# A change to a kernel

A Trainium2 kernel in raw Bass. Each change is traced through the code before it is run; then its result is given, and at the end why.

## The inputs

From the reference program:

~~~python
D_MODEL = 1024
BATCH = 1
SEQ = 512
DEPTH = 1
HEAD_DIM = 64
N_HEADS_A = 8
N_KV_A = 2
N_HEADS_B = 8
N_KV_B = 2
WIDTH_A = N_HEADS_A * HEAD_DIM
WIDTH_B = N_HEADS_B * HEAD_DIM
MIX_WIDTH = WIDTH_A + WIDTH_B
Q_BLOCK = 128
WINDOW = 128
GRID_W = 64
ROPE_THETA = 10000.0
EPS = 1e-6
D_FF = ((8 * D_MODEL + 3 * 256 - 1) // (3 * 256)) * 256
IN_COLS = (N_HEADS_A + 2 * N_KV_A + N_HEADS_B + 2 * N_KV_B) * HEAD_DIM
SPLITS = tuple(int(s) for s in np.cumsum([WIDTH_A, N_KV_A * HEAD_DIM, N_KV_A * HEAD_DIM,
                                           WIDTH_B, N_KV_B * HEAD_DIM])[:])
PLE_DIM = 256
D_POOL = D_MODEL // 2
POOL_WINDOWS = (2, 4, 8, 16)
N_POOL_GROUPS = len(POOL_WINDOWS)
POOL_GROUP_DIM = D_POOL // N_POOL_GROUPS
SB_HEADS = 8
SB_HEAD_DIM = 64
D_SB = SB_HEADS * SB_HEAD_DIM
D_FF_2 = ((8 * D_MODEL // 3 + 255) // 256) * 256
D_IN = D_POOL + 3 * D_SB + 2 * D_MODEL
RMS_EPS = 1e-6
_drawn_inputs = setup_inputs
def setup_inputs(seed=0):
    out = dict(first_inputs(seed))
    for name, value in second_inputs(seed + 1).items():
        if name != "x":
            out[name + "_2"] = value
    return out
def setup_inputs(seed=0):
    import zlib
    import numpy as np
    out = dict(_drawn_inputs(seed))
    spreads = {}
    factors = {'sink_b': 8.0,
     'norm_mix_2': 7.882,
     'pool_scale_2': 8.0,
     'norm_ffn_2': 19.236,
     'norm_ple_2': 64.0,
     'norm_final_2': 7.431,
     'p_2': 3.765,
     'w_ple_gate_2': 5.641,
     'w_ple_proj_2': 3.772}
    for name, (base, spread) in spreads.items():
        noise = np.random.default_rng([zlib.crc32(name.encode()), seed]).standard_normal(out[name].shape)
        drawn = base * np.exp(spread * noise) if base else spread * noise
        out[name] = __import__('jax').numpy.asarray(drawn.astype(out[name].dtype))
    for name, factor in factors.items():
        out[name] = (out[name] * factor).astype(out[name].dtype)
    return out
~~~

## The kernel

This version passes the check below. Parts that the changes do not touch are left out, as marked.

~~~python
D = 1024
S = 512
P = 128
KD = D // P
FF = 2816
KF = FF // P
HD = 64
NH = 8
NB = S // P
EPS = 1e-6
SCALE = HD ** -0.5
POOL_WINDOWS = (2, 4, 8, 16)
PADW = 16
# ... lines 14 to 41 left out
G_SINK = G_QN + 4
G_COLS = G_SINK + NH
C_ID, C_ONE, C_TRI, C_NEG1, C_SMASK = (P * i for i in range(5))
C_INVC = 5 * P
C1_AT = C_INVC + 4 * PADW
C_HONE, C_MASK = C1_AT, C1_AT + 2 * P
C_COSA, C_SINA, C_COSB, C_SINB = (C1_AT + 4 * P + S * i for i in range(4))
C_COLS = C_SINB + S
SINK_AT = 3 * P
ORDER1 = [5, 4, 0, 10, 1, 2, 6, 3, 7, 8, 9, 11]
LATE1 = 9
LATE_ROPE, LATE_TR, LATE_V = {9: 4, 10: 13}, 23, 25
V1 = [5, 11]
NORMED = [4, 0, 1, 2, 3]
ROPED = [c for c in ORDER1 if c not in V1]
# ... lines 57 to 59 left out
STEPS = [(0, 2 * c + n, b, 0, NB) for c in range(NH // 2) for b in range(NB) for n in range(2)] + [
    (1, 2 * c + n, b, max(b - 1, 0), min(b + 2, NB)) for c in range(NH // 2) for b in range(NB) for n in range(2)]
def build(nc, xT, pT, weights, gains, consts, outT):
# ... lines 63 to 70 left out
    with ctx:
        def sb(name, shape, dt=f32, stack=ctx):
            return stack.enter_context(nc.sbuf_tensor(name, shape, dt))
# ... lines 74 to 80 left out
        with ExitStack() as attention:
            sb("w_hi_first", [P, 2, RAW], stack=attention)
            PT3 = sb("PT3", [P, NB, S], stack=attention)
# ... lines 84 to 92 left out
        ident = sb("ident", [P, P])
        ones = sb("ones", [P, P])
        gain = sb("gain", [P, G_COLS])
        stat = sb("stat", [P, 5, NB])
# ... lines 97 to 104 left out
        sqsum = sb("sqsum", [P, S])
        with ExitStack() as shared:
            diag = sb("diag", [P, NB, P], stack=shared)
        factors_sb = sb("factors_sb", [P, S])
        with ExitStack() as lowpart:
            h_lo = sb("h_lo", [P, KD, S], f32r, lowpart)
# ... lines 111 to 113 left out
        h_hi = sb("h_hi", [P, KD, S], f32r)
        with ExitStack() as st:
# ... lines 116 to 120 left out
            QA = sb("QA", [P, NH // 2, S], stack=st)
            QB = sb("QB", [P, NH // 2, S], stack=st)
            KA = sb("KA", [P, 2, S], stack=st)
            KB = sb("KB", [P, 2, S], stack=st)
            prob = sb("prob", [P, 3, S], stack=st)
            VA = sb("VA", [P, NB, P], stack=st)
            VB = sb("VB", [P, NB, P], stack=st)
            with ExitStack() as st2:
                c1 = sb("c1", [P, C_COLS - C1_AT], stack=st2)
            sb("c1_head", [P, C_COSA - C1_AT], stack=st)
            sb("c1_tables", [P, 4 * S], stack=st)
            PT = sb("PT", [P, 2, NB, S], stack=st)
            ysq = sb("ysq", [P, 2, S], stack=st)
            rt = sb("rt", [P, 5, S], stack=st)
# ... lines 135 to 142 left out
        with ExitStack() as st:
            with ExitStack() as st2:
                Q2 = sb("Q2", [P, 4, S], stack=st2)
                K2 = sb("K2", [P, 4, S], stack=st2)
                V2 = sb("V2", [P, NB, S], stack=st2)
# ... lines 148 to 161 left out
            GB = sb("GB", [P, KD, S], stack=st)
            UP = sb("UP", [P, 4, S], stack=st)
            inv_count = sb("inv_count", [P, 4 * PADW], stack=st)
            c2 = sb("c2", [P, 4 * P], f32r, st)
        with ExitStack() as st:
# ... lines 167 to 173 stand in the diff
        gate_ready = sem("gate_ready")
        hi_ready, lo_ready = sem("hi_ready"), sem("lo_ready")
        first_landed = [sem(f"first_landed{q}") for q in range(4)]
        first_hi, first_lo = sem("first_hi"), sem("first_lo")
        wq_landed, wq_hi_ready, wq_lo_ready = (sem(n) for n in ("wq_landed", "wq_hi_ready", "wq_lo_ready"))
        pool_done, pool_out = sem("pool_done"), sem("pool_out")
        group_done = sem("group_done")
        evac_act, evac_dve = sem("evac_act"), sem("evac_dve")
        x_landed = [sem(f"x_landed{i}") for i in range(5)]
        gain_landed, c0_landed, c1_landed, c2_landed, p_landed = (
# ... lines 184 to 192 stand in the diff
                             "pt_ready", "av_done", "ot_ready"))
        z_done, ln_done, sp_ready, sp_masked, cum_done, a_done, av2_done, ob_ready = (
            sem(n) for n in ("z_done", "ln_done", "sp_ready", "sp_masked", "cum_done", "a_done", "av2_done", "ob_ready"))
        c2_ready, sp_hi, sp_lo = sem("c2_ready"), sem("sp_hi"), sem("sp_lo")
        v2tr_done, v2_ready = sem("v2tr_done"), sem("v2_ready")
# ... lines 198 to 223 left out
        class Norm:
            def __init__(self, n, kind, before):
                self.n, self.before = n, before
# ... lines 227 to 243 left out
        n_group_a.r_bank = n_group_a.ss_bank = n_mix_pre.r_bank = n_mix_pre.ss_bank = SIDE_BANK
# ... lines 245 to 275 left out
                USED += [GROUP[phase, j + per - 1] for j in range(0, n, per)]
        assert len(USED) == N_UNITS
        block = ctx.enter_context(nc.Block())
        PT_slots = [PT[:, 0, :, :], PT[:, 1, :, :], w_raw[2][:, :].rearrange("p (k s) -> p k s", k=NB), PT3[:, :, :]]
# ... lines 280 to 285 stand in the diff
            return 4 + (s + 1) % 2
        def out_bank(c):
            return 6 if c < 7 else 5
        def roped_upto(j):
            return sum(c not in V1 for c in ORDER1[:j + 1])
# ... lines 291 to 342 left out
        def _(pool):
            def sum_squares(nm):
                if nm.before is not None:
                    pool.wait_ge(*nm.before.total(1))
                nc.gpsimd.memset(sqsum[:, :], 0.0).then_inc(nm.summed.sem, 1)
                for j in range(nm.sums - 1):
                    pool.wait_ge(*nm.squares(j + 1))
                    pool.wait_ge(*nm.summed(j + 1))
                    nc.gpsimd.tensor_tensor(sqsum[:, :], sqsum[:, :], sq[:, j % 2, :], ALU.add
                                            ).then_inc(nm.summed.sem, 1)
            def zero_masked(t):
                for at in (0, 512, 896, 1024):
                    v = t[:, at:at + P]
                    last = nc.gpsimd.affine_select(out=v, in_=v, compare_op=ALU.is_gt, fill=0.0, base=0,
# ... lines 357 to 363 stand in the diff
                pool.wait_ge(sp_ready, h + 1)
                zero_masked(E2[:, h % 2, :]).then_inc(sp_masked, 1)
            for nm in norms[7:]:
                sum_squares(nm)
        @block.tensor
        def _(pe):
            def mm(out, lhsT, rhs, start=True, stop=True, loose=False):
                return nc.tensor.matmul(out, lhsT, rhs, start=start, stop=stop, skip_group_check=loose)
            def three(bank, slot, t, hi, lo, start, stop):
                whi = (wp_hi if slot is None else w_hi[slot])[:, t * P:(t + 1) * P]
                wlo = (wp_lo if slot is None else w_lo[slot])[:, t * P:(t + 1) * P]
                mm(ps[:, bank, :], whi, hi, start, False)
                mm(ps[:, bank, :], whi, lo, False, False)
                return mm(ps[:, bank, :], wlo, hi, False, stop)
# ... lines 378 to 381 left out
            def group(slot, t0, ks, bank, hi, lo, start=True, stop=True, ready=None, hooks={}):
                for n, k in enumerate(ks):
                    if n in hooks:
                        hooks[n]()
                    if ready is not None:
# ... lines 387 to 390 left out
            def first_units(phase, u, units, ks, hi, lo, readies, before={}, per=2):
                for n, (k, ready) in enumerate(zip(ks, readies)):
                    if n in before:
                        before[n]()
# ... lines 395 to 407 left out
            def parts_of(count):
                return [count(k + 1) for k in KS]
            def unit(phase, u, j0, nchunks, ks, hi, lo, after=None, hooks={}):
                pe.wait_ge(lo_ready, u)
                for c in range(nchunks):
                    wait_bank(phase, j0 + c)
                    group(u % SLOTS, c * len(ks), ks, BANK[phase, j0 + c], hi, lo, hooks=hooks.get(j0 + c, {}))
                    if after:
                        after(j0 + c)
            def total(nm):
                if nm.before is None:
                    pe.wait_ge(c0_landed, 32)
                for src, ready, n in ((sqsum[:, :], nm.summed, nm.n), (sq[:, (nm.n - 1) % 2, :], nm.squares, nm.n)):
                    pe.wait_ge(*ready(n))
                    for b in range(NB):
                        last = mm(ps[:, nm.ss_bank, b:b + 1], src[:, b * P:(b + 1) * P], ones[:, 0:1],
                                  ready is nm.summed and b == 0, True, loose=True)
                last.then_inc(nm.total.sem, 1)
            def wide_total(nm):
                pe.wait_ge(*nm.summed(nm.sums))
# ... lines 428 to 433 stand in the diff
                    pe.wait_ge(*nm.before.factor_used)
                for b in range(NB):
                    last = spread(ps[:, nm.r_bank, b * P:(b + 1) * P], b)
                last.then_inc(nm.factor.sem, 1)
            KS = range(KD)
            def item(j):
                c = ORDER1[j]
                if c in V1:
                    pe.wait_ge(evac_act, EVAC["in1", j][1])
                    for b in range(NB):
                        last = nc.tensor.transpose(ps[:, vee_bank(j), b * P:(b + 1) * P],
                                                   y_of(j)[:, b * P:(b + 1) * P], ident[:, :])
                    last.then_inc(vtr_done, 1)
                    return
                if c in NORMED:
                    n = NORMED.index(c)
                    if n:
                        pe.wait_ge(hvar_ready, n)
# ... lines 452 to 462 stand in the diff
                kind, h, b, k0, k1 = STEPS[2 * t]
                c = h // 2
                if t >= 2:
                    pe.wait_ge(exp_done, 2 * t - 2)
                else:
                    pe.wait_ge(evac_act, EVAC["in1", 10 + t][1])
# ... lines 469 to 474 stand in the diff
                    pe.wait_ge(v_ready, 2)
                q, k = (QA, KA) if kind == 0 else (QB, KB)
                w = (k1 - k0) * P
                at = SINK_AT - w if kind else 0
                if kind:
                    pe.wait_ge(sink_ready, 2 * (t - 16) + 2)
                for n in range(2):
                    r = slice(HD * n, HD * n + HD)
                    last = mm(ps[:, (2 * t + n) % 4, at:at + w], q[r, c, b * P:(b + 1) * P],
                              k[r, (c // 2 + n) % 2, k0 * P:k1 * P], True, kind == 0, loose=True)
                if kind:
                    for n in range(2):
                        bank = (2 * t + n) % 4
                        if b:
                            last = mm(ps[:, bank, at:at + P], ident_r[:, :], mask_r[:, 0, :], False, True, loose=True)
                        if b + 1 < NB:
                            last = mm(ps[:, bank, at + w - P:at + w], ident_r[:, :], mask_r[:, 1, :], False, True,
                                      loose=True)
                last.then_inc(s_done, 1)
            first_units("in1", 0, 1, KS, h_hi, h_lo, parts_of(n_mix_pre.lo))
            def beside(j):
                if j == 2:
                    total(n_mix_pre)
                if j == 3:
# ... lines 499 to 506 stand in the diff
                    if c:
                        pe.wait_ge(ot_ready, c)
                    else:
                        pe.wait_ge(hvar_ready, len(NORMED))
                    pe.wait_ge(pt_ready, 8 * (c + 1))
                order = ([(kb, 0, NB) for kb in range(NB)] if 2 * c < NH else
                         [(1, 0, 3), (0, 0, 2), (2, 1, 4), (3, 2, 4)])
                kb, q0, q1 = order[n]
                for g in (2 * c, 2 * c + 1):
                    r, v, kv = HD * (g % 2), (VA if g < NH else VB), (g % NH) // 4
                    part = mm(ps[r:r + HD, out_bank(c), q0 * P:q1 * P], v[:, kb, kv * HD:(kv + 1) * HD],
                              PT_slots[g % 4][:, kb, q0 * P:q1 * P], n == 0, n == len(order) - 1, loose=True)
# ... lines 519 to 521 left out
            for s, (kind, h, b, k0, k1) in enumerate(STEPS):
                if s and s % 2 == 0:
                    scores(s // 2 + 1)
# ... lines 525 to 531 left out
                for kb in range(k0, k1):
                    last = nc.tensor.transpose(ps[:, tr_bank(s), (kb - k0) * P:(kb - k0 + 1) * P],
                                               prob[:, s % 3, (kb - k0) * P:(kb - k0 + 1) * P], ident[:, :])
                last.then_inc(tr_done, 1)
                if s == 0:
                    scores(1)
# ... lines 538 to 547 left out
            first_units("out1", U_OUT1, 2, KS, h_hi, h_lo,
                        [nm.lo(k + 1) for nm in (n_group_a, n_group_b) for k in range(4)],
                        {1: total_group_b, 2: lambda: factor(n_group_b)})
            for u in range(2, UNITS_OUT1):
                unit("out1", U_OUT1 + u, 2 * u, 2, KS, h_hi, h_lo)
# ... lines 553 to 558 left out
            def ple_late(j):
                pe.wait_ge(wl_lo_ready, 1)
                wait_bank("plel", j)
                for k in range(2):
                    whi, wlo = (wl[:, j, part, k * P:(k + 1) * P] for part in range(2))
                    bank = ps[:, BANK["plel", j], :]
                    mm(bank, whi, p_hi[:, k, :], k == 0, False)
                    mm(bank, whi, p_lo[:, k, :], False, False)
                    last = mm(bank, wlo, p_hi[:, k, :], False, k == 1)
                last.then_inc(group_done, 1)
            def ffn(phase, down, u_ff, u_down, nm, mids0, wide):
                if wide:
                    first_units(phase, u_ff, 2, KS, h_hi, h_lo, parts_of(nm.lo), {KD - 1: lambda: wide_total(nm)})
                else:
                    first_units(phase, u_ff, 1, KS, h_hi, h_lo, parts_of(nm.lo))
                    unit(phase, u_ff + 1, 2, 2, KS, h_hi, h_lo, hooks={2: {3: lambda: wide_total(nm)}})
                for u in range(2, UNITS_FF):
                    unit(phase, u_ff + u, 2 * u, 2, KS, h_hi, h_lo)
# ... lines 577 to 594 left out
            def vee(i):
# ... lines 596 to 598 left out
                for b in range(NB):
                    last = nc.tensor.transpose(ps[:, 4 + i % 2, b * P:(b + 1) * P],
                                               hf[:, i % 2, b * P:(b + 1) * P], ident[:, :])
                last.then_inc(v2tr_done, 1)
            first_units("in2", U_IN2, 2, KS, h_hi, h_lo, parts_of(n_mix2.lo), {KD - 1: lambda: wide_total(n_mix2)})
            for u in range(2, 8):
                unit("in2", U_IN2 + u, 2 * u, 2, KS, h_hi, h_lo,
                     after=lambda j: vee(j - 9) if 9 <= j < 13 else None)
            def pool_map(i, bank):
# ... lines 608 to 610 left out
                mm(ps[:, bank, :], wq_hi[:, wt], pl_hi[:, i, :], True, False)
                mm(ps[:, bank, :], wq_hi[:, wt], pl_lo[:, i, :], False, False)
                mm(ps[:, bank, :], wq_lo[:, wt], pl_hi[:, i, :], False, True).then_inc(pool_done, 1)
# ... lines 614 to 637 left out
            def cumulate(h):
# ... lines 639 to 647 left out
                for kb in range(NB):
                    last = mm(Z[:, ZAT[kb]:ZAT[kb] + P], c2[:, 3 * P:4 * P], c2[:, 2 * P:3 * P], False, True,
                              loose=True)
# ... lines 651 to 678 left out
            first_units("out2", U_OUT2, 1, KS, m_hi, m_lo, parts_of(Count(m_lo_ready)))
            for u in range(1, UNITS_OUT2):
                unit("out2", U_OUT2 + u, 2 * u, 2, KS, m_hi, m_lo)
            ffn("ff2", "down2", U_FF2, U_DOWN2, n_ffn2, KF, False)
            first_units("pleg", U_PLEG, 1, KS, h_hi, h_lo, parts_of(n_ple.lo))
            for u in range(1, 4):
                unit("pleg", U_PLEG + u, 2 * u, 2 if u < 3 else 1, KS, h_hi, h_lo,
                     hooks={2: {3: lambda: wide_total(n_ple)}})
            def final_part(i, src):
                for b in (2 * i, 2 * i + 1):
                    last = mm(ps[:, SUM_BANKS[i], b:b + 1], src[:, b * P:(b + 1) * P], ones[:, 0:1],
                              src is sums and b == 2 * i, True, loose=True)
# ... lines 691 to 699 left out
            for i in range(2):
                bank = ps[:, GATE_BANKS[i], half_of(i)]
                for k in KS:
                    t = slice((KD + k) * P, (KD + k + 1) * P)
                    mm(bank, w_hi[slot][:, t], h_hi[:, k, half_of(i)], k == 0, False)
                    mm(bank, w_hi[slot][:, t], h_lo[:, k, half_of(i)], False, False)
                    last = mm(bank, w_lo[slot][:, t], h_hi[:, k, half_of(i)], False, k == KD - 1)
                last.then_inc(half_done, 1)
            sums, square = sqsum[:, :], sq[:, 1, :]
# ... lines 709 to 717 left out
        def _(act):
            n_self = [0]
            def link(ins):
                n_self[0] += 1
                ins.then_inc(act_self, 1)
                act.wait_ge(act_self, n_self[0])
            def af(out, in_, func, **kw):
                return nc.scalar.activation(out, in_, func, **kw)
            def split(u):
                slot, width = u % SLOTS, tiles_of(u)
                act.wait_ge(*landed(u))
                af(w_hi[slot][:, 0:width * P], w_raw[slot][:, 0:width * P], ACT.Copy).then_inc(hi_ready, 1)
# ... lines 730 to 735 left out
            def guess(nm):
                act.wait_ge(*nm.var(1))
                link(af(stat[:, 1, :], stat[:, 0, :], ACT.Ln))
                af(stat[:, 2, :], stat[:, 1, :], ACT.Exp, scale=-0.5).then_inc(nm.guess.sem, 1)
            def high_one(nm, dst, k, n0):
                act.wait_ge(*nm.f32(k + 1))
                af(dst[:, n0 + k, :], hf[:, k % 2, :], ACT.Copy).then_inc(nm.hi.sem, 1)
            def high(nm, dst, n0=0):
                for k in range(nm.n):
                    high_one(nm, dst, k, n0)
            def late_part(nm, name, k):
                af(h_hi[:, k, :], X[:, k, :], ACT.Copy, scale=gcol(name, k)).then_inc(nm.hi.sem, 1)
                square(nm, k, X[:, k, :])
            def wide_guess(nm):
                act.wait_ge(*nm.var(1))
                link(af(hf[:, 1, :], hf[:, 0, :], ACT.Ln, scale=-2.0))
                af(hf[:, 1, :], hf[:, 1, :], ACT.Exp, scale=-0.5).then_inc(nm.guess.sem, 1)
            tables(LN_EXP)
            act.dma_start(gain[:, :], gains[:, :]).then_inc(gain_landed, 16)
            act.dma_start(ident[:, :], consts[:, C_ID:C_ID + P]).then_inc(c0_landed, 16)
            act.dma_start(ones[:, :], consts[:, C_ONE:C_ONE + P]).then_inc(c0_landed, 16)
            act.wait_ge(gain_landed, 16)
            for k in range(KD):
                if k < 2 or k % 2 == 0:
                    act.wait_ge(x_landed[k if k < 2 else k // 2 + 1], 16)
                af(h_hi[:, k, :], X[:, k, :], ACT.Copy, scale=gcol("norm_mix_pre", k)).then_inc(n_mix_pre.hi.sem, 1)
                if k % 2 == 0:
                    act.wait_ge(first_landed[k // 2], 16)
                    af(quarter(w_hi[0], k // 2), quarter(w_raw[0], k // 2), ACT.Copy).then_inc(first_hi, 1)
                if k == 0:
                    act.dma_start(c1[:, :], consts[:, C1_AT:]).then_inc(c1_landed, 16)
# ... lines 767 to 772 left out
            af(p_hi[:, :, :], hf[:, :, :], ACT.Copy).then_inc(p_hi_ready, 1)
            def vee_block(j, b):
                c = ORDER1[j]
                v = af((VA if c == 5 else VB)[:, b, :], ps[:, vee_bank(j), b * P:(b + 1) * P], ACT.Copy,
                       scale=stat[:, 3, b:b + 1])
                if b == NB - 1:
                    v.then_inc(v_ready, 1)
            def finish(j):
                c = ORDER1[j]
                if c in V1:
                    act.wait_ge(vtr_done, V1.index(c) + 1)
                    act.wait_ge(*n_mix_pre.root(1))
                    for b in range(NB):
# ... lines 786 to 793 stand in the diff
                    k = KA if c == 4 else KB
                    act.wait_ge(roped, ROPED.index(c) + 1)
                    for i in range(2):
                        last = af(k[HD * (1 - i):HD * (2 - i), 1, :], k[HD * i:HD * i + HD, 0, :], ACT.Copy)
                    last.then_inc(keys_ready, 1)
            act.wait_ge(c0_landed, 32)
            act.wait_ge(c1_landed, 16)
            af(ident_r[:, :], ident[:, :], ACT.Copy).then_inc(masks_ready, 1)
            af(mask_r[:, :, :], c1[:, C_MASK - C1_AT:C_MASK - C1_AT + 2 * P].rearrange("p (m c) -> p m c", m=2),
               ACT.Copy).then_inc(masks_ready, 1)
            def evacuate(j):
                c = ORDER1[j]
                act.wait_ge(group_done, GROUP["in1", j])
                if j == LATE1:
                    act.wait_ge(p_lo_ready, 1)
                if c in NORMED:
                    n = NORMED.index(c)
                    if n >= 2:
                        act.wait_ge(hsum_done, n - 1)
                    af(ysq[:, n % 2, :], ps[:, BANK["in1", j], :], ACT.Square).then_inc(ysq_ready, 1)
                af(y_of(j), ps[:, BANK["in1", j], :], ACT.Copy).then_inc(evac_act, 1)
# ... lines 815 to 820 stand in the diff
                if j == 1:
                    split(2)
                if j == 2:
                    guess(n_mix_pre)
                    finish(0)
# ... lines 826 to 833 stand in the diff
                act.wait_ge(tr_done, s + 1)
                if c >= 2 and s % 8 == 0:
                    act.wait_ge(av_done, c - 1)
                n = k1 - k0
                af(PT_slots[(2 * c + s % 2) % 4][:, k0:k1, b * P:(b + 1) * P],
                   ps[:, tr_bank(s), 0:n * P].rearrange("p (b c) -> p b c", b=n), ACT.Copy).then_inc(pt_ready, 1)
            def copy_out(c):
                act.wait_ge(av_done, c + 1)
                af(OT[:, c, :], ps[:, out_bank(c), :], ACT.Copy).then_inc(ot_ready, 1)
# ... lines 843 to 845 left out
            for s, (kind, h, b, k0, k1) in enumerate(STEPS):
# ... lines 847 to 850 left out
                at = SINK_AT + 1 - w if kind else 0
                af(prob[:, s % 3, 0:w], ps[:, s % 4, at:at + w], ACT.Exp, bias=nmax[:, s:s + 1],
# ... lines 853 to 861 left out
                if LATE_V <= s < LATE_V + NB:
# ... lines 863 to 867 left out
                if NORM_A_STEP + 10 <= s < NORM_A_STEP + 14:
                    high_one(n_group_a, h_hi, s - (NORM_A_STEP + 10), 0)
# ... lines 870 to 878 left out
            high(n_group_b, h_hi, 4)
            split(U_OUT1 + 2)
            act.wait_ge(wp_landed, 16)
            af(wp_hi[:, 0:RAW // 2], wp_raw[:, 0:RAW // 2], ACT.Copy).then_inc(wp_hi_ready, 1)
            af(wl[:, :, 0, :], wp_raw[:, RAW // 2:RAW].rearrange("p (c x) -> p c x", c=4), ACT.Copy
               ).then_inc(wp_hi_ready, 1)
            for j in range(KD):
                act.wait_ge(group_done, GROUP["out1", j])
                square(n_mix_post, j, ps[:, j % 4, :])
                af(F1[:, j, :], ps[:, j % 4, :], ACT.Copy).then_inc(evac_act, 1)
# ... lines 889 to 891 left out
            def ple_out(phase, j):
                act.wait_ge(group_done, GROUP[phase, j])
                af(PP[:, j + 4 * (phase == "plel"), :], ps[:, BANK[phase, j], :], ACT.Copy).then_inc(evac_act, 1)
# ... lines 895 to 904 left out
            def ffn(phase, u_ff, mids0, nm, wide):
                for i in range(KF // 2):
# ... lines 907 to 911 left out
                    for c in range(2):
                        act.wait_ge(prod_ready, mids0 + 2 * i + 1 + c)
                        af(mid_hi[:, 2 * i + c, :], hf[:, c, :], ACT.Copy).then_inc(prod_hi, 1)
# ... lines 915 to 923 left out
            def down1(j):
                square(n_ffn_post, j, ps[:, j % 2, :])
                af(F[:, j, :], ps[:, j % 2, :], ACT.Copy).then_inc(evac_act, 1)
# ... lines 927 to 940 left out
            def finish_vee(i):
                act.wait_ge(v2tr_done, i + 1)
                af(V2[:, :, i * P:(i + 1) * P], ps[:, 4 + i % 2, :].rearrange("p (b c) -> p b c", b=NB),
                   ACT.Copy).then_inc(v2_ready, 1)
            for u in range(2, 8):
                split(U_IN2 + u + 2)
                if u == 3:
                    act.wait_ge(wq_landed, 16)
                    af(wq_hi[:, :], wq_raw[:, :], ACT.Copy).then_inc(wq_hi_ready, 1)
                if u == 2:
                    act.wait_ge(c2_landed, 32)
                    af(c2[:, 0:3 * P], E2[:, 0, 0:3 * P], ACT.Copy).then_inc(c2_ready, 1)
                    af(c2[:, 3 * P:4 * P], ident[:, :], ACT.Copy).then_inc(c2_ready, 1)
# ... lines 954 to 957 left out
            def copy_ob(c):
                act.wait_ge(av2_done, c + 1)
                af(OB[:, c, :], ps[:, 7, :], ACT.Copy).then_inc(ob_ready, 1)
            def pl_high(i):
                act.wait_ge(pooled, i + 1)
                af(pl_hi[:, i, :], UP[:, i, :], ACT.Copy).then_inc(pl_hi_ready, 1)
# ... lines 964 to 967 left out
            def ya_high(i):
                act.wait_ge(pool_out, i + 1)
                act.wait_ge(group_done, GROUP["in2", 31])
                af(h_hi[:, i, :], UP[:, i, :], ACT.Copy).then_inc(ya_hi, 1)
            act.wait_ge(c2_ready, 2)
            for i in range(NH // 2):
# ... lines 974 to 976 left out
                for n in range(2):
# ... lines 978 to 980 left out
                    af(e, e, ACT.Ln, bias=1.0).then_inc(ln_done, 1)
                for n in range(2):
                    act.wait_ge(sp_masked, 2 * i + n + 1)
                    af(E2_hi[:, n, :], E2[:, n, :], ACT.Copy).then_inc(sp_hi, 1)
# ... lines 985 to 987 left out
                af(A2[:, 0, :], Z2[0], ACT.Exp).then_inc(a_done, 1)
                act.wait_ge(cum_done, 2 * i + 2)
                af(A2[:, 1, :], Z2[1], ACT.Exp).then_inc(a_done, 1)
# ... lines 991 to 994 left out
            def yb_high(i):
                act.wait_ge(ob_ready, i + 1)
                act.wait_ge(group_done, GROUP["in2", 31])
                af(h_hi[:, 4 + i, :], OB[:, i, :], ACT.Copy).then_inc(yb_hi, 1)
# ... lines 999 to 1010 left out
            for j in range(KD):
                act.wait_ge(merged, j + 1)
                af(m_hi[:, j, :], GB[:, j, :], ACT.Copy).then_inc(m_hi_ready, 1)
# ... lines 1014 to 1047 left out
            def half_guess(i):
                b = slice(2 * i, 2 * i + 2)
                act.wait_ge(*n_final.var(i + 1))
                link(af(stat[:, 1, b], stat[:, 0, b], ACT.Ln))
                af(stat[:, 2, b], stat[:, 1, b], ACT.Exp, scale=-0.5).then_inc(n_final.guess.sem, 1)
# ... lines 1053 to 1065 left out
        def _(dve):
# ... lines 1067 to 1071 left out
            def link(ins):
                dve.wait_ge(dve_self, mark(ins))
            def tt(out, a, b, op):
                return nc.vector.tensor_tensor(out, a, b, op)
            def ts(out, a, s1, op0, s2=None, op1=None):
                return (nc.vector.tensor_scalar(out, a, s1, s2, op0, op1) if op1 is not None
                        else nc.vector.tensor_scalar(out, a, s1, None, op0))
            def stt(out, a, s, b, op0, op1):
                return nc.vector.scalar_tensor_tensor(out=out, in0=a, scalar=s, in1=b, op0=op0, op1=op1)
# ... lines 1081 to 1087 left out
            def refine(out, v, r0):
                link(stt(out, v, -0.5, r0, ALU.mult, ALU.mult))
                link(tt(out, out, r0, ALU.mult))
                return stt(out, out, 1.5, r0, ALU.add, ALU.mult)
            def variance(nm, width=D):
                dve.wait_ge(*nm.total(1))
                ts(stat[:, 0, :], ps[:, nm.ss_bank, 0:NB], 1.0 / width, ALU.mult, EPS, ALU.add
                   ).then_inc(nm.var.sem, 1)
            def wide_factors(nm):
                dve.wait_ge(*nm.total(1))
                ts(hf[:, 0, :], ps[:, nm.ss_bank, :], -0.5 / D, ALU.mult, -0.5 * EPS, ALU.add).then_inc(nm.var.sem, 1)
                dve.wait_ge(*nm.guess(1))
                link(tt(hf[:, 0, :], hf[:, 0, :], hf[:, 1, :], ALU.mult))
                link(tt(hf[:, 0, :], hf[:, 0, :], hf[:, 1, :], ALU.mult))
                stt(factors_sb[:, :], hf[:, 0, :], 1.5, hf[:, 1, :], ALU.add, ALU.mult).then_inc(nm.f32.sem, 1)
                dve.wait_ge(*nm.f32(1))
            def factors(nm):
                dve.wait_ge(*nm.guess(1))
                refine(stat[:, 3, :], stat[:, 0, :], stat[:, 2, :]).then_inc(nm.root.sem, 1)
            def apply_one(nm, src, name, dst_hi, dst_lo, k, n0):
                if k < nm.n:
# ... lines 1109 to 1112 left out
                    stt(hf[:, k % 2, :], src[:, k, :], gcol(name, k), ps[:, nm.r_bank, :], ALU.mult, ALU.mult
# ... lines 1114 to 1121 left out
            def late_low(nm, name, k):
                dve.wait_ge(*nm.hi(k + 1))
                stt(h_lo[:, k, :], X[:, k, :], gcol(name, k), h_hi[:, k, :].bitcast(f32), ALU.mult, ALU.subtract
                    ).then_inc(nm.lo.sem, 1)
            def scaled(bank, out, scale=None):
                if scale is None:
                    return tt(out, bank, factors_sb[:, :], ALU.mult)
                return stt(out, bank, scale, factors_sb[:, :], ALU.mult, ALU.mult)
            def apply_post(nm, f, name, added, late, late_name, u_split):
                dve.wait_ge(*nm.factor(1))
                for k in range(KD + 1):
                    if k < KD:
# ... lines 1134 to 1136 left out
                        stt(step, f[:, k, :], gcol(name, k), ps[:, R_BANK, :], ALU.mult, ALU.mult
# ... lines 1138 to 1140 left out
                    if k < KD:
                        dve.wait_ge(*nm.f32(k + 1))
                        tt(X[:, k, :], X[:, k, :], step, ALU.add).then_inc(x_new[0], 1)
# ... lines 1144 to 1150 left out
                        ).then_inc(first_lo, 1)
            split(1)
            dve.wait_ge(p_hi_ready, 1)
            low(p_lo[:, :, :], hf[:, :, :], p_hi[:, :, :]).then_inc(p_lo_ready, 1)
            split(2)
# ... lines 1156 to 1164 stand in the diff
                dve.wait_ge(*n_mix_pre.factor(1))
                for at in (C_COSB - C1_AT, C_SINB - C1_AT):
                    last = tt(c1[:, at:at + S], c1[:, at:at + S], ps[:, SIDE_BANK, :], ALU.mult)
                last.then_inc(n_mix_pre.f32.sem, 1)
# ... lines 1169 to 1174 stand in the diff
                    return
                normed, key = c in NORMED, c in (4, 10)
                cos, sin = (at - C1_AT for at in ((C_COSA, C_SINA) if normed else (C_COSB, C_SINB)))
# ... lines 1178 to 1205 stand in the diff
                if part == 0:
                    dve.wait_ge(evac_act, EVAC["in1", j][1])
                    late_marks[j] = mark(swapped(crossed, y_of(j)))
                elif part == 1:
                    stt(straight, y_of(j), SCALE, c1[:, C_COSB - C1_AT:C_COSB - C1_AT + S], ALU.mult, ALU.mult)
                elif part == 2:
                    dve.wait_ge(dve_self, late_marks[j])
                    late_marks[j] = mark(stt(crossed, crossed, SCALE, c1[:, C_SINB - C1_AT:C_SINB - C1_AT + S],
                                             ALU.mult, ALU.mult))
                else:
                    dve.wait_ge(dve_self, late_marks[j])
# ... lines 1217 to 1224 stand in the diff
                    split(j // 2 + 2)
                if j == 2:
                    scale_tables()
            def negmax(s):
# ... lines 1229 to 1232 left out
                at, end = (SINK_AT - (k1 - k0) * P, SINK_AT + 1) if kind else (0, S)
                nc.vector.tensor_reduce(nmax[:, s:s + 1], ps[:, s % 4, at:end], AX.X, ALU.max,
# ... lines 1235 to 1238 left out
            for s, (kind, h, b, k0, k1) in enumerate(STEPS):
                w = (k1 - k0) * P
                dve.wait_ge(exp_done, s + 1)
                if s + 4 < 64 and STEPS[s + 4][0]:
                    at = G_SINK + STEPS[s + 4][1]
                    nc.vector.tensor_copy(ps[:, s % 4, SINK_AT:SINK_AT + 1], gain[:, at:at + 1]).then_inc(sink_ready, 1)
                link(nc.vector.reciprocal(rden[:, s:s + 1], den[:, s:s + 1]))
                ts(prob[:, s % 3, 0:w], prob[:, s % 3, 0:w], rden[:, s:s + 1], ALU.mult).then_inc(pn_ready, 1)
                negmax(s + 2)
                for j, at in LATE_ROPE.items():
                    for part in range(4):
                        if s == at + 2 * part:
# ... lines 1251 to 1255 left out
                if NORM_A_STEP + 9 <= s < NORM_A_STEP + 14:
                    apply_one(n_group_a, OT[:, 0:4, :], "group_norm_a", h_hi, h_lo, s - (NORM_A_STEP + 9), 0)
            variance(n_group_b, 4 * P)
            factors(n_group_b)
            apply(n_group_b, OT[:, 4:8, :], "group_norm_b", h_hi, h_lo, 4)
# ... lines 1261 to 1271 left out
            def ffn(phase, u_ff, mids0, nm, wide):
                wide_factors(nm)
                for i in range(KF // 2):
# ... lines 1275 to 1281 left out
                    for c in range(2):
# ... lines 1283 to 1288 left out
                        tt(hf[:, c, :], hf[:, c, :], sq[:, c, :], ALU.mult).then_inc(prod_ready, 1)
# ... lines 1290 to 1300 left out
            def chunk2(j):
# ... lines 1302 to 1304 left out
                dst = (K2[:, j, :] if j < 4 else Q2[:, j - 4, :] if j < 8 else hf[:, j % 2, :] if j < 12 else
                       UP[:, j - 12, :] if j < 16 else (GA if j < 24 else GB)[:, j % 8, :])
                scaled(ps[:, BANK["in2", j], :], dst, SCALE if 4 <= j < 8 else None).then_inc(evac_dve, 1)
# ... lines 1308 to 1317 left out
            def pool_group(g):
# ... lines 1319 to 1322 left out
                while step < w:
                    dst = hf[:, n % 2, :]
                    nc.vector.tensor_copy(dst[:, 0:step], src[:, 0:step])
                    link(tt(dst[:, step:S], src[:, step:S], src[:, 0:S - step], ALU.add))
                    src, step, n = dst, 2 * step, n + 1
                tmp = hf[:, n % 2, 0:PADW]
                link(tt(tmp, src[:, 0:PADW], inv_count[:, g * PADW:(g + 1) * PADW], ALU.mult))
                tt(u[:, 0:PADW], tmp, u[:, 0:PADW], ALU.subtract)
                stt(u[:, PADW:S], src[:, PADW:S], 1.0 / w, u[:, PADW:S], ALU.mult, ALU.subtract
# ... lines 1332 to 1336 left out
            def softplus(h):
                dve.wait_ge(ln_done, h + 1)
                e = E2[:, h % 2, :]
                stt(e, Z2[h % 2], 0.0, e, ALU.max, ALU.add).then_inc(sp_ready, 1)
# ... lines 1341 to 1358 left out
            for j in range(4):
                dve.wait_ge(ya_hi, j + 1)
                low(h_lo[:, j, :], UP[:, j, :], h_hi[:, j, :]).then_inc(ya_lo, 1)
            for i in range(4):
                dve.wait_ge(yb_hi, i + 1)
                low(h_lo[:, 4 + i, :], OB[:, i, :], h_hi[:, 4 + i, :]).then_inc(yb_lo, 1)
            for j in range(KD):
                dve.wait_ge(sig_ready, j // 2 + 1)
                dve.wait_ge(group_done, GROUP["bra", j])
                tt(GA[:, j, :], GA[:, j, :], ps[:, j % 4, :], ALU.mult).then_inc(evac_dve, 1)
                if j % 4 == 3:
                    split(U_BRA + j // 4 + 2)
            for j in range(KD):
                dve.wait_ge(sig_ready, 4 + j // 2 + 1)
                dve.wait_ge(group_done, GROUP["brb", j])
                tt(GB[:, j, :], GB[:, j, :], ps[:, j % 4, :], ALU.mult).then_inc(evac_dve, 1)
                dve.wait_ge(evac_dve, EVAC["brb", j][1])
                tt(GB[:, j, :], GB[:, j, :], GA[:, j, :], ALU.add).then_inc(merged, 1)
# ... lines 1377 to 1380 left out
            for j in range(KD):
                dve.wait_ge(group_done, GROUP["out2", j])
                tt(X[:, j, :], X[:, j, :], ps[:, j % 4, :], ALU.add).then_inc(evac_dve, 1)
# ... lines 1384 to 1389 left out
            for j in range(KD):
# ... lines 1391 to 1393 left out
                tt(X[:, j, :], X[:, j, :], ps[:, j % 2, :], ALU.add).then_inc(evac_dve, 1)
# ... lines 1395 to 1403 left out
            def gate_out(j):
                dve.wait_ge(gate_ready, j + 1)
                link(tt(hf[:, j % 2, :], hf[:, j % 2, :], PP[:, j, :], ALU.mult))
                tt(X[:, j, :], X[:, j, :], hf[:, j % 2, :], ALU.add).then_inc(x_new[1], 1)
# ... lines 1408 to 1418 left out
            def half_gate_out(i):
# ... lines 1420 to 1422 left out
                tt(X[:, KD - 1, h], X[:, KD - 1, h], hf[:, 1, h], ALU.add).then_inc(half_added, 1)
            def half_variance(i):
                b = slice(2 * i, 2 * i + 2)
                dve.wait_ge(*n_final.total(i + 1))
                ts(stat[:, 0, b], ps[:, SUM_BANKS[i], b], 1.0 / D, ALU.mult, EPS, ALU.add).then_inc(n_final.var.sem, 1)
            def half_factors(i):
                b = slice(2 * i, 2 * i + 2)
                dve.wait_ge(*n_final.guess(i + 1))
                refine(stat[:, 3, b], stat[:, 0, b], stat[:, 2, b]).then_inc(n_final.root.sem, 1)
            def half_apply(i, k0, k1):
                dve.wait_ge(*n_final.factor(i + 1))
                for k in range(k0, k1):
                    stt(OUT[:, k, half_of(i)], X[:, k, half_of(i)], gcol("norm_final_2", k),
                        ps[:, FACTOR_BANKS[i], 0:HALF], ALU.mult, ALU.mult).then_inc(out_ready, 1)
# ... lines 1437 to 1476 left out
def pack(ts, per):
    import numpy as np
    ts = ts.reshape(-1, per, P, P).transpose(0, 2, 1, 3).reshape(-1, P, per * P)
# ... lines 1480 to 1527 left out
~~~

## The check

Each version is built for the chip and then run in the instruction-level simulator with its race detector on. The run must end, and the outputs must be finite and agree with the reference within bounds. A version can fail by a data race, a semaphore race, a deadlock, NaN or inf, wrong values, a read of memory that it has not written, or a refusal by the build. The simulator fills memory that was never written with NaN and refuses most reads of bytes that still belong to an earlier tile.

## Change 1, to the kernel above

~~~diff
--- before.py
+++ after.py
@@ -167,7 +167,7 @@
             OUT = sb("OUT", [P, KD, S], stack=st)
         ps = ctx.enter_context(nc.psum_tensor("ps", [P, 8, S], f32))
         R_BANK, SS_BANK, STEP_BANK = 4, 5, 6
-        EPS_BANK, HSUM_BANK, SIDE_BANK = 3, 6, 7
+        SPREAD_BANK, HSUM_BANK, SIDE_BANK = 3, 6, 7
         raw_landed = [sem(f"raw_landed{i}") for i in range(SLOTS)]
         wp_landed, wp_hi_ready, wp_lo_ready, wl_lo_ready = (
             sem(n) for n in ("wp_landed", "wp_hi_ready", "wp_lo_ready", "wl_lo_ready"))
@@ -184,9 +184,9 @@
             sem(n) for n in ("gain_landed", "c0_landed", "c1_landed", "c2_landed", "p_landed"))
         p_hi_ready, p_lo_ready = sem("p_hi_ready"), sem("p_lo_ready")
         dve_self, act_self = sem("dve_self"), sem("act_self")
-        ysq_ready, hsum_done, hvar_ready, hguess_ready, v_ready, eps_diag, eps_ready = (
+        ysq_ready, hsum_done, hvar_ready, hguess_ready, hroot_ready, hwide_ready, hspread, v_ready = (
             sem(n) for n in ("ysq_ready", "hsum_done", "hvar_ready", "hguess_ready",
-                             "v_ready", "eps_diag", "eps_ready"))
+                             "hroot_ready", "hwide_ready", "hspread", "v_ready"))
         vtr_done, roped, keys_ready = sem("vtr_done"), sem("roped"), sem("keys_ready")
         masks_ready, s_done, nmax_ready, exp_done, pn_ready, tr_done, pt_ready, av_done, ot_ready = (
             sem(n) for n in ("masks_ready", "scores_done", "negmax_ready", "exp_done", "prob_normed", "transposed",
@@ -280,6 +280,9 @@
         y_last = [sq[:, 1, :], hf[:, 0, :], hf[:, 1, :], sq[:, 0, :]]
         def y_of(j):
             return PP[:, j, :] if j < KD else y_last[j - KD]
+        def head_stat(i, n):
+            return rt[:, 4, 32 * n + 8 * i:32 * n + 8 * i + 8]
+        eps_columns = rt[:, 4, S - 8:S]
         def vee_bank(j):
             return 4 if j < LATE1 else SIDE_BANK
         def tr_bank(s):
@@ -357,7 +360,6 @@
                                                    pattern=[[1, P]], channel_multiplier=-1)
                 return last
             sum_squares(n_mix_pre)
-            pool.wait_ge(hvar_ready, len(NORMED))
             for nm in norms[1:7]:
                 sum_squares(nm)
             for h in range(NH):
@@ -428,6 +430,14 @@
                 mm(ps[:, nm.ss_bank, :], ones[:, :], sqsum[:, :]).then_inc(nm.total.sem, 1)
             def spread(out, b):
                 return nc.tensor.transpose(out, stat[:, 3, b:b + 1].to_broadcast([P, P]), ident[:, :])
+            def spread_heads(n):
+                pe.wait_ge(hwide_ready, n + 1)
+                if n:
+                    pe.wait_ge(roped, ROPED.index(NORMED[n - 1]) + 1)
+                for b in range(NB):
+                    last = nc.tensor.transpose(ps[:, SPREAD_BANK, b * P:(b + 1) * P],
+                                               rt[:, 2 + n % 2, b * P:(b + 1) * P], ident[:, :])
+                last.then_inc(hspread, 1)
             def factor(nm):
                 pe.wait_ge(*nm.root(1))
                 if nm.before is not None:
@@ -452,11 +462,12 @@
                     else:
                         pe.wait_ge(c1_landed, 16)
                     pe.wait_ge(ysq_ready, n + 1)
-                    mm(ps[:, HSUM_BANK, :], c1[:, C_HONE - C1_AT:C_HONE - C1_AT + P], ysq[:, n % 2, :]
-                       ).then_inc(hsum_done, 1)
-            def eps_row():
-                pe.wait_ge(eps_diag, 1)
-                mm(ps[:, EPS_BANK, :], ones[:, :], rt[:, 4, :]).then_inc(eps_ready, 1)
+                    at = C_HONE - C1_AT
+                    for b in range(NB):
+                        o = 8 * n + 2 * b
+                        last = mm(ps[:, HSUM_BANK, o:o + 2], ysq[:, n % 2, b * P:(b + 1) * P], c1[:, at:at + P:HD],
+                                  n == 0 and b == 0, True, loose=True)
+                    last.then_inc(hsum_done, 1)
             def scores(t):
                 if t >= 32:
                     return
@@ -469,6 +480,8 @@
                 if kind == 0 and b == 0:
                     pe.wait_ge(roped, roped_upto(ORDER1.index(c)))
                     pe.wait_ge(keys_ready, 1)
+                if t == 1:
+                    pe.wait_ge(roped, ROPED.index(NORMED[-1]) + 1)
                 if t == 16:
                     pe.wait_ge(roped, len(ROPED))
                     pe.wait_ge(keys_ready, 2)
@@ -499,8 +512,10 @@
                     factor(n_mix_pre)
                 for i in (0, 1) if j == 2 else (j - 1,) if j <= LATE1 else ():
                     item(i)
+                if j >= 2 and j - 2 <= LATE1 and ORDER1[j - 2] in NORMED:
+                    spread_heads(NORMED.index(ORDER1[j - 2]))
             for u in range(1, UNITS_IN1):
-                unit("in1", u, 2 * u, 2, KS, h_hi, h_lo, after=beside, hooks={3: {3: eps_row}, 11: {4: lambda: scores(0)}})
+                unit("in1", u, 2 * u, 2, KS, h_hi, h_lo, after=beside, hooks={11: {4: lambda: scores(0)}})
             pe.wait_ge(v_ready, 1)
             def weighted(c, n):
                 if n == 0:
@@ -786,8 +801,16 @@
                         vee_block(j, b)
                 elif c in NORMED:
                     act.wait_ge(hvar_ready, NORMED.index(c) + 1)
-                    link(af(rt[:, 3, :], rt[:, 2, :], ACT.Ln))
-                    af(rt[:, 3, :], rt[:, 3, :], ACT.Exp, scale=-0.5).then_inc(hguess_ready, 1)
+                    n = NORMED.index(c)
+                    link(af(head_stat(1, n), head_stat(0, n), ACT.Ln))
+                    af(head_stat(2, n), head_stat(1, n), ACT.Exp, scale=-0.5).then_inc(hguess_ready, 1)
+            def widen(j):
+                n = NORMED.index(ORDER1[j])
+                act.wait_ge(hroot_ready, n + 1)
+                if n >= 2:
+                    act.wait_ge(hspread, n - 1)
+                af(rt[:, 2 + n % 2, :].rearrange("p (c h) -> p c h", h=HD),
+                   head_stat(3, n).unsqueeze(2).to_broadcast([P, 2 * NB, HD]), ACT.Copy).then_inc(hwide_ready, 1)
             def swap_keys(j):
                 c = ORDER1[j]
                 if c in (4, 10):
@@ -815,6 +838,8 @@
             for j in range(11):
                 if j in (3, 5, 7, 9):
                     split(j // 2 + 2)
+                if j >= 2 and ORDER1[j - 2] in NORMED:
+                    widen(j - 2)
                 evacuate(j)
                 if j == 10:
                     split(UNITS_IN1 + 1)
@@ -826,8 +851,8 @@
                     finish(1)
                 if 3 <= j <= LATE1:
                     finish(j - 1)
-                if 3 <= j <= LATE1:
-                    swap_keys(j - 2)
+                if 4 <= j <= LATE1:
+                    swap_keys(j - 3)
             def copy_pt(s):
                 kind, h, b, k0, k1 = STEPS[s]
                 c = s // 8
@@ -1156,9 +1181,8 @@
             dve.wait_ge(c0_landed, 32)
             variance(n_mix_pre)
             dve.wait_ge(*n_mix_pre.var(1))
-            for b in range(NB):
-                last = ts(rt[:, 4, b * P:(b + 1) * P], ident[:, :], stat[:, 0, b:b + 1], ALU.mult, EPS, ALU.mult)
-            last.then_inc(eps_diag, 1)
+            for n in range(2):
+                ts(eps_columns[:, n:8:2], stat[:, 0, :], EPS, ALU.mult)
             factors(n_mix_pre)
             dve.wait_ge(c1_landed, 16)
             def scale_tables():
@@ -1169,6 +1193,11 @@
                 dve.wait_ge(*n_mix_pre.f32(1))
             def swapped(out, y):
                 return nc.vector.stream_shuffle(out, y, PARTNER)
+            def finish_normed(j):
+                c = ORDER1[j]
+                dve.wait_ge(hspread, NORMED.index(c) + 1)
+                dst, scale = (KA[:, 0, :], 1.0) if c == 4 else (QA[:, c, :], SCALE)
+                stt(dst, y_of(j), scale, ps[:, SPREAD_BANK, :], ALU.mult, ALU.mult).then_inc(roped, 1)
             def rope(j):
                 c = ORDER1[j]
                 if c in V1:
@@ -1178,28 +1207,30 @@
                 at = G_KN if key else G_QN
                 scale, scale_rot = ((gain[:, at:at + 1], gain[:, at + 2:at + 3]) if normed else
                                     (1.0, 1.0) if key else (SCALE, SCALE))
-                i_roped = ROPED.index(c)
-                if i_roped:
-                    dve.wait_ge(roped, i_roped)
+                before = ORDER1[j - 1] if ORDER1[j - 1] in NORMED else None
+                if before is None and j > 1:
+                    dve.wait_ge(roped, ROPED.index(c))
                 straight, crossed = rt[:, 0, :], rt[:, 1, :]
                 if normed:
-                    dve.wait_ge(hsum_done, NORMED.index(c) + 1)
-                    stt(rt[:, 2, :], ps[:, HSUM_BANK, :], 1.0 / HD, sqsum[:, :], ALU.mult, ALU.add
+                    n = NORMED.index(c)
+                    dve.wait_ge(hsum_done, n + 1)
+                    stt(head_stat(0, n), ps[:, HSUM_BANK, 8 * n:8 * n + 8], 1.0 / HD, eps_columns, ALU.mult, ALU.add
                         ).then_inc(hvar_ready, 1)
                 dve.wait_ge(evac_act, EVAC["in1", j][1])
                 m = mark(swapped(crossed, y_of(j)))
                 stt(straight, y_of(j), scale, c1[:, cos:cos + S], ALU.mult, ALU.mult)
                 dve.wait_ge(dve_self, m)
                 link(stt(crossed, crossed, scale_rot, c1[:, sin:sin + S], ALU.mult, ALU.mult))
+                if before is not None:
+                    finish_normed(j - 1)
                 out = y_of(j)
-                dst = ((KA if normed else KB)[:, 0, :] if key else (QA[:, c, :] if normed else QB[:, c - 6, :]))
                 if not normed:
+                    dst = KB[:, 0, :] if key else QB[:, c - 6, :]
                     tt(dst, straight, crossed, ALU.add).then_inc(roped, 1)
                     return
                 link(tt(out, straight, crossed, ALU.add))
-                dve.wait_ge(hguess_ready, NORMED.index(c) + 1)
-                link(refine(rt[:, 4, :], rt[:, 2, :], rt[:, 3, :]))
-                stt(dst, out, 1.0 if key else SCALE, rt[:, 4, :], ALU.mult, ALU.mult).then_inc(roped, 1)
+                dve.wait_ge(hguess_ready, n + 1)
+                refine(head_stat(3, n), head_stat(0, n), head_stat(2, n)).then_inc(hroot_ready, 1)
             def late_rope(j, part):
                 i_roped = ROPED.index(ORDER1[j])
                 straight, crossed = rt[:, 0, :], rt[:, 1, :]
@@ -1217,8 +1248,6 @@
                     tt(QB[:, ORDER1[j] - 6, :], straight, crossed, ALU.add).then_inc(roped, 1)
                     dve.wait_ge(roped, i_roped + 1)
             late_marks = {}
-            dve.wait_ge(eps_ready, 1)
-            link(nc.vector.tensor_copy(sqsum[:, :], ps[:, EPS_BANK, :]))
             for j in range(1, LATE1):
                 rope(j)
                 if j % 2 == 0:
~~~

### Trace

1. Hunks in order.
 - `EPS_BANK` becomes `SPREAD_BANK`, still PSUM bank 3.
 - Semaphores `eps_diag` and `eps_ready` go; `hroot_ready`, `hwide_ready` and `hspread` come.
 - `head_stat(i, n)` and `eps_columns` are slices of `rt[:, 4, :]`.
 - Pool loses its wait on `hvar_ready` before `norms[1:7]`.
 - PE gains `spread_heads`: four transposes of `rt[:, 2 + n % 2]` into bank 3.
 - The head sum becomes four two-column matmuls into bank 6, and `eps_row` goes.
 - `scores(1)` gains a `roped` wait; `beside` calls `spread_heads`.
 - ACT: `finish` works on 8 columns, `widen` is new, and `swap_keys` moves one trip later.
 - DVE: `eps_columns` is written, `finish_normed` is deferred into the next `rope`, and the `sqsum` copy goes.

2. Layout of `rt[:, 4, :]`. `head_stat(i, n)` covers columns 32n+8i to 32n+8i+7, so n=0 takes 0..31 and n=4 takes 128..159. `eps_columns` is 504..511. Nothing overlaps. Is any column read before it is written? Slot 0 comes from the DVE `stt`, 1 and 2 from ACT `Ln` and `Exp`, and 3 from `refine`. `eps_columns[:, n:8:2]` for n=0,1 fills all eight columns from `stat[:, 0, :]`, after `dve.wait_ge(*n_mix_pre.var(1))`. Those two writes carry no link, but `factors` runs `refine` with two links before `rope(1)` reads them, so intervening DVE instructions have been waited on. Closed.

3. Head-sum arithmetic. The stationary operand is `ysq[:, n % 2, b*P:(b+1)*P]`, which puts tokens on output partitions. The moving operand `c1[:, at:at + P:HD]` has `at` = 0 and picks columns 0 and 64, one per head. Output column 8n+2b+h matches `eps_columns` at 2b+h and stays within 40 columns of bank 6. The old epsilon row was EPS times `stat[:, 0]` per token; this is the same quantity with tokens on partitions. The scale `1.0 / HD` is unchanged.

4. Accumulate bits in bank 6. Only `n == 0 and b == 0` starts. The Trainium skill's PSUM page says such a matmul clears the whole bank over its quadrants, and that a later matmul without the flag overwrites where the bit is clear. All 128 output partitions are written, and each later matmul uses fresh columns, so each overwrites. Does another printed user write bank 6 in between? `out_bank(c)` is 6, but `weighted` for c=0 waits `hvar_ready` for 5. PE against the DVE read: `pe.wait_ge(hvar_ready, n)` holds matmul n until read n-1 is done. No collision.

5. Widening. `rt[:, 2 + n % 2, :]` viewed as [P, 8, 64] receives `head_stat(3, n)` broadcast to the same shape, so column b·128+h·64+i holds token (block b)'s factor for head h. Transposing each 128 block gives [dimension, token], the layout of `y_of(j)`. RAW goes through `hroot_ready`. For WAR, n=2 waits `hspread` 1 before rewriting slot 2, and n=4 waits 3. Both equal the completion of spread n-2. Closed.

6. Order of `roped`. ORDER1 puts the normed chunks at j=1,2,4,5,7 (c=4,0,1,2,3).
 - `rope(1)` emits none; `rope(2)` emits 1 for c=4.
 - `rope(3)` emits 2 for c=0, then 3 for c=10.
 - `rope(4)` waits 3 and emits none; `rope(5)` emits 4.
 - `rope(6)` emits 5 and 6; `rope(7)` waits 6; `rope(8)` emits 7 and 8.

 Each value equals `ROPED.index(c) + 1`, so `roped_upto`, `swap_keys` and the late ropes keep their meaning. All increments come from DVE in program order.

7. Scratch reuse on DVE. May `rope(2)` overwrite `crossed` without a `roped` wait? `rope(1)` closes its reads with `link(tt(out, straight, crossed, ALU.add))`. Wherever `before` is set, the previous rope was a normed one with that link. `rope(4)` and `rope(7)` follow unnormed ones and do wait `roped`. `finish_normed` reads `y_of(j-1)`, written by the same linked `tt`. Its operands are one SBUF and one PSUM tensor, which is legal.

8. Deadlock, first trips. PE at `beside(2)` does items 0 and 1, giving `hsum_done` 1. `rope(1)` raises `hvar_ready` 1; ACT's `finish(1)`, in the j=2 trip, raises `hguess_ready` 1; `rope(1)` raises `hroot_ready` 1. ACT at j=3 runs `split(3)`, then `widen(1)`, then `evacuate(3)`. PE at `beside(3)` issues `factor`, `item(2)` (needing `hvar_ready` 1 and `ysq_ready` 2, both earlier), then `spread_heads(0)`, needing only `hwide_ready` 1. `rope(2)` gets `hsum_done` 2 and `hspread` 1, emits `roped` 1, then needs `hguess_ready` 2 from `finish(2)`, which ACT reaches at the end of j=3. `evacuate(3)` depends on group 3, already issued. No cycle.

9. Middle trips. At `beside(4)` `spread_heads(1)` needs `hwide_ready` 2 (ACT j=4, after `rope(2)`) and `roped` 1. `rope(3)` takes `hspread` 2. At j=4 ACT's `swap_keys(1)` waits `roped` 1, already coming from `rope(2)`. At the old trip, j=3, it would have preceded `widen(2)`; at j=4 `widen(2)` leads. `swap_keys(3)` at j=6 waits 3, from `rope(3)`. `beside(6)`: `item(5)` needs `hvar_ready` 3 and `ysq_ready` 4; `spread_heads(2)` needs `hwide_ready` 3 and `roped` 2. `rope(5)` then obtains `hsum_done` 4 and `hspread` 3. Unit 3 needs `lo_ready` 3, given after `rope(2)`; unit 4 needs 4, after `rope(4)`.

10. Last trips. `beside(7)`: `spread_heads(3)` waits `roped` 4, from `rope(5)`. `beside(8)`: `item(7)` gives `hsum_done` 5. `rope(7)` needs `hguess_ready` 5 from `finish(7)` at ACT j=8. ACT j=9 runs `widen(7)`; `beside(9)` runs `spread_heads(4)` with `roped` 5; `rope(8)` finishes chunk 3. Unit 5 needs `lo_ready` 5, given after `rope(6)`. `hspread` ends at 5. Closed.

11. Bank 3. PE rewrites it only after `roped` says the preceding factor was read. Who writes it next? `scores(1)` uses banks (2t+n)%4 = 2 and 3, and it now waits `roped` ≥ 6+1 = 7, the read of c=3. `scores(0)` uses banks 0 and 1 only. The bank table for "in1" is left out, so whether a projection chunk uses bank 3 is not printed. The score waits, evacuation 10 for banks 0 and 1 and 11 for 2 and 3, fit a rotation over banks 0 to 2.

12. Removed Pool wait. It protected `sqsum` while it held the epsilon row for `rope`. The `tensor_copy` writer and the `stt` reader of that row are both gone. The next memset still waits `nm.before.total(1)` where `before` is set. The Norm list is left out, but the printed form covers the matmul read of the old sum. No other printed reader of `sqsum` stands in this phase.

13. Build legality. ACT takes a zero-step broadcast input in SBUF; partitions come from dim 0 only. The fp32 transposes match the ones already present. Strided slices and `unsqueeze` are builder calls whose handling is not visible; nothing printed rules them out. SBUF and PSUM allocations do not grow.

14. No fault is found. The riskiest new access is the repeated PE write and DVE read of bank 3, ending with `scores(1)`; the `roped` waits, above all `pe.wait_ge(roped, ROPED.index(NORMED[-1]) + 1)`, close it. The forecast is a pass, with residual doubt over the omitted bank table.

Verdict before the run: it passes the check (chance of passing: 83 in 100).

### Result

The version passed the check. It also gave the right result on a Trainium2 chip.

## Why change 1 passed

A near version failed with a data race:

~~~text
PsumBankConflict: PSUM bank conflict (core 0): PE WRITE(ps) and the earlier DVE READ(ps) both use PSUM bank 6, partitions 0-31, and nothing orders them: the earlier instruction is DVE instruction #22 and engine PE is only synchronized with DVE instructions through #21.
[cut]
~~~

From that version to this one:

~~~diff
--- before.py
+++ after.py
@@ -458,5 +458,7 @@
                 if c in NORMED:
                     n = NORMED.index(c)
-                    if n == 0:
+                    if n:
+                        pe.wait_ge(hvar_ready, n)
+                    else:
                         pe.wait_ge(c1_landed, 16)
                     pe.wait_ge(ysq_ready, n + 1)
~~~

The easiest place to break is PSUM bank 6. Each normed chunk's head sum now writes its own columns, `o = 8 * n + 2 * b`, while DVE reads `ps[:, HSUM_BANK, 8 * n:8 * n + 8]` for the chunk before. No bytes are shared, so a wait between them can look needless. The deciding rule comes from the Trainium skill's PSUM page, and the message applies it too: two engines conflict per bank × 32-partition quadrant, even at disjoint columns.

`pe.wait_ge(hvar_ready, n)` keeps it right. DVE's `stt` into `head_stat(0, n)` increments `hvar_ready` on completion, so matmuls for chunk n start only after n reads. That wait also stands in the kernel before the change.

The near version kept only `if n == 0:` with `pe.wait_ge(c1_landed, 16)`. For later chunks PE then waited on `ysq_ready`, an ACT semaphore. At n = 1 it does not cover that DVE read: ACT raises it in `evacuate(2)`, before `finish(1)` waits on `hvar_ready`. Its message reports PE write against DVE read in bank 6, with PE synchronized only through #21 and the read being #22. The likely pair is a later head-sum matmul and an earlier `stt` in `rope`; the message names no source line.

Bank 3 is closed by the `roped` waits in `spread_heads` and `scores(1)`.

The trace in hindsight. The forecast was right. Step 4 decided it: "PE against the DVE read: `pe.wait_ge(hvar_ready, n)` holds matmul n until read n-1 is done", the very line missing in the near version. Step 14 ranked bank 3 as riskier; the near run's message names bank 6, and since that version kept the bank 3 waits it does not test bank 3. Step 11 guessed a rotation over banks 0 to 2 from the score waits, because the bank table is left out; step 12 rested on the omitted Norm list, and step 13 on unseen builder handling of `unsqueeze` and strided slices. The pass settles that the build accepts those calls and that the checker finds no conflict on bank 3 and no race on `sqsum`.

To carry over. When partial results of successive chunks move to separate columns of one PSUM bank, check that the next TensorE write still waits for the other engine's read of the previous columns, since conflicts go by bank and quadrant, not by address.
